# A change to a kernel

A Trainium2 kernel in raw Bass. Each change is traced through the code before it is run; then its result is given, and at the end why.

## The inputs

From the reference program:

~~~python
D_MODEL = 1024
BATCH = 1
SEQ = 512
DEPTH = 2
MIX_WIDTH = D_MODEL
MLA_WIDTH = D_MODEL // 2
SGU_WIDTH = D_MODEL // 4
POOL_WIDTH = D_MODEL // 4
MLA_HEADS = 4
V_HEAD = MLA_WIDTH // MLA_HEADS
QK_NOPE = 64
QK_ROPE = 32
QK_HEAD = QK_NOPE + QK_ROPE
Q_LORA = D_MODEL // 4
KV_LORA = D_MODEL // 8
ROPE_THETA = 10000.0
Q_BLOCK = 128
SGU_HEADS = 4
SGU_HEAD_DIM = SGU_WIDTH // SGU_HEADS
CHUNK = 128
POOL_WINDOWS = (2, 4, 8, 16)
POOL_GROUPS = len(POOL_WINDOWS)
POOL_GROUP_DIM = POOL_WIDTH // POOL_GROUPS
IN_WIDTH = Q_LORA + KV_LORA + QK_ROPE + 2 * SGU_WIDTH + POOL_WIDTH
FFN_HIDDEN = -(-8 * D_MODEL // (3 * 256)) * 256
EPS = 1e-6
N_MIXERS = 3
PLE_DIM = 256
D_FF = 4 * D_MODEL
RMS_EPS = 1e-6
SC_WIDTH = 3
ATTN_HEAD_DIM = 128
ATTN_HEADS_PER_GROUP = D_MODEL // ATTN_HEAD_DIM
DILATED_PATTERNS = ((128, 1), (512, 4), (2048, 16))
N_ATTN_GROUPS = len(DILATED_PATTERNS)
ROPE_THETA_2 = 500000.0
ROPE_DIM = ATTN_HEAD_DIM // 4
D_RNN = 1280
N_LRU_BLOCKS = 10
def setup_inputs(seed=0):
    out = dict(first_inputs(seed))
    for name, value in second_inputs(seed + 1).items():
        if name != "x":
            out[name + "_2"] = value
    return out
def setup_inputs(seed=0):
    import zlib
    import numpy as np
    out = dict(_drawn_inputs(seed))
    spreads = {}
    factors = {'g_mix_norm': 3.517,
     'g_q_lat': 8.0,
     'g_kv_lat': 4.245,
     'g_q_head': 7.304,
     'g_k_head': 7.752,
     'g_sgu_v': 46.781,
     'b_spatial': 34.461,
     'g_out_mla': 19.668,
     'g_out_sgu': 25.855,
     'g_out_pool': 30.512,
     'g_ffn_norm': 6.238,
     'norm_ple_2': 64.0,
     'norm_mix_2': 8.0,
     'norm_mlp_2': 8.0,
     'attn_w_qkv_2': 8.0,
     'attn_w_o_2': 8.0,
     'ple_w_gate_2': 3.58}
    for name, (base, spread) in spreads.items():
        noise = np.random.default_rng([zlib.crc32(name.encode()), seed]).standard_normal(out[name].shape)
        drawn = base * np.exp(spread * noise) if base else spread * noise
        out[name] = __import__('jax').numpy.asarray(drawn.astype(out[name].dtype))
    for name, factor in factors.items():
        out[name] = (out[name] * factor).astype(out[name].dtype)
    return out
~~~

## The kernel

This version passes the check below. Parts that the changes do not touch are left out, as marked.

~~~python
import math
from contextlib import ExitStack, contextmanager
import numpy as np
import concourse.bass as bass
from concourse import mybir
F32 = mybir.dt.float32
F32R = mybir.dt.float32r
BF16 = mybir.dt.bfloat16
I32 = mybir.dt.int32
ACT = mybir.ActivationFunctionType
ALU = mybir.AluOpType
P = 128
# ... lines 13 to 16 left out
NOPE, QK_HEAD, V_HEAD, HEADS = 64, 96, 128, 4
# ... lines 18 to 23 left out
BLOCKS = 16
SLAB = BLOCKS * P
EPS = 1e-6
MASKED = -1e30
TOK = T // P
LOW_PIECES = 4
HALF = T // 2
LAST_TILES = [(m, slice(0, T), m) for m in range(6)] + \
    [(m, slice(h * HALF, (h + 1) * HALF), (6 if h == 0 else 0) + m - 6) for h in range(2) for m in (6, 7)]
COLUMNS = [("mix_norm", 16), ("ffn_norm", 16), ("q_lat", 4), ("kv_lat", 2), ("q_head", 2), ("k_head", 2), ("k_nope", 2), ("q_nope", 2),
           ("out_mla", 8), ("out_sgu", 4), ("out_pool", 4), ("pool_scale", 4),
           ("norm_mix_2", 16), ("norm_mlp_2", 16), ("norm_ple_2", 16), ("norm_final", 8), ("conv", 24),
           ("eps", 1), ("half_pi", 1), ("inv_freq", 1), ("sign", 1)]
COLUMN_AT = {name: sum(n for _, n in COLUMNS[:i]) for i, (name, _) in enumerate(COLUMNS)}
N_COLUMNS = sum(n for _, n in COLUMNS)
KINDS = {
    "mix":   dict(slabs=10, tiles=19, drains=(7, 6, 8, 8, 14, 12, 14, 12), hidden=0, squares=16, sums=4),
    "ffn":   dict(slabs=33, tiles=29, drains=(12, 12, 12, 12, 1, 1, 1, 2), hidden=22, squares=8, sums=1),
    "conv":  dict(slabs=16, tiles=16, drains=(5, 5, 5, 5, 5, 5, 1, 2), hidden=8, squares=8, sums=1),
    "mlp":   dict(slabs=32, tiles=30, drains=(10, 10, 10, 10, 2, 2, 2, 3), hidden=32, squares=8, sums=1),
    "ple":   dict(slabs=5, tiles=11, drains=(2, 2, 2, 2, 2, 2, 2, 3), hidden=0, squares=8, sums=1),
    "attn":  dict(slabs=40, tiles=46, drains=(13, 13, 13, 13, 7, 7, 8, 8), hidden=0, squares=8, sums=1),
    "final": dict(slabs=0, tiles=0, drains=(0, 0, 0, 0, 0, 0, 0, 1), hidden=0, squares=8, sums=1),
}
ORDER = [("mix", 0, "mix_norm"), ("ffn", 0, "ffn_norm"), ("mix", 1, "mix_norm"), ("ffn", 1, "ffn_norm"),
# ... lines 49 to 51 left out
class Phase:
    def __init__(self, kind, layer, gain, before):
        self.kind, self.layer = kind, layer
        self.gain = COLUMN_AT[gain] + layer * DT
        self.slab = before.slab + KINDS[before.kind]["slabs"] if before else 0
        self.tile = before.tile + KINDS[before.kind]["tiles"] if before else 0
        self.hidden = before.hidden + KINDS[before.kind]["hidden"] if before else 0
        self.norm = before.norm + 1 if before else 0
        self.squares = before.squares + KINDS[before.kind]["squares"] if before else 0
        self.sums = before.sums + KINDS[before.kind]["sums"] if before else 0
        self.from_psum = before is not None and before.kind != "ple"
        self.added_up = before.added_up + (DT if before.from_psum else 0) if before else 0
        self.drain = [a + b for a, b in zip(before.drain, KINDS[before.kind]["drains"])] if before else [0] * 8
# ... lines 65 to 113 left out
def build(nc, a):
    ctx = ExitStack()
    with ctx:
# ... lines 117 to 148 left out
        with ExitStack() as s:
            qk1 = sb("qk1", [P, 2 * HEADS, T], F32, s)
            vt1 = sb("v_tok1", [P, TOK, HEADS * V_HEAD], F32, s)
            lath = sb("lat_high", [P, 3, T], F32R, s)
            latl = sb("lat_low", [P, 3, T], F32R, s)
# ... lines 154 to 170 left out
            nar = sb("token_cols", [P, 232], F32, s)
            areas = [nar]
# ... lines 173 to 210 left out
        def mean_of(b):
            return nar[:, 56 + 4 * b:60 + 4 * b]
        def root_of(b):
            return nar[:, 16 + 4 * b:20 + 4 * b]
        ps = ctx.enter_context(nc.psum_tensor("psum", [P, 8, T], F32))
# ... lines 216 to 220 left out
        drained = [sem(f"drained{b}") for b in range(8)]
# ... lines 222 to 320 left out
            return p.slab + KINDS[p.kind]["slabs"] - 4, p.tile + KINDS[p.kind]["tiles"] - 4
# ... lines 322 to 324 left out
            s, t = p.slab + KINDS[p.kind]["slabs"], p.tile + KINDS[p.kind]["tiles"] - (DT - 1)
            return [(tile_done, t + m + 1) for m in range(DT - 1)] + [(slab_done, s)]
        def turned_count(p, r):
            return p.drain[6 + r % 2] + (5 if r % 2 == 0 else 3) + r // 2 + 1
# ... lines 329 to 390 left out
        def _(pool):
# ... lines 392 to 456 left out
            def windows(p):
                tt = pool.tensor_tensor
                for f in range(2):
                    chain(pool.memset(pin[:, f, 0:16], 0.0))
                    n = T + 16
                    pool.wait_ge(drained[2 + f], p.drain[2 + f] + 3)
# ... lines 463 to 482 left out
            def branch_sum(p, n):
                pool.wait_ge(squares_ready, p.squares + DT + 2 * (n + 1))
                pool.wait_ge(summed, p.sums + n + 1)
# ... lines 486 to 566 left out
        def _(pe):
            def triple(out, wa, wb, ra, rb, start, stop):
                pe.matmul(out, wa, ra, start=start, stop=False)
                pe.matmul(out, wa, rb, start=False, stop=False)
                return pe.matmul(out, wb, ra, start=False, stop=stop)
            def blk(s, b):
                return wh[:, s, b * P:(b + 1) * P], wl[:, s, b * P:(b + 1) * P]
            def tiles(t):
# ... lines 575 to 578 left out
            def take(p, b):
                at_least(pe, drained[b], p.drain[b] + used[b])
                used[b] += 1
            def start_phase(p):
                used[:] = [0] * 8
            sums = [0, 0]
            def rms_sum(p):
# ... lines 586 to 588 left out
                pe.wait_ge(squares_added, sums[0])
                pe.matmul(ps[:, 7, :], ones[:], W[:, ACC, :], start=True, stop=True).then_inc(summed, 1)
            def token_sum(p, b, tiles):
# ... lines 592 to 594 left out
                pe.wait_ge(squares_added, sums[0])
# ... lines 596 to 598 left out
            def busy_work(b, n):
                for _ in range(n):
                    pe.matmul(ps[:, b, :], xh[:, 0, 0:P], xh[:, 0, :], start=True, stop=True)
# ... lines 602 to 672 left out
            def up(p, j0, slabs, opening):
# ... lines 674 to 678 left out
                base = [p.drain[b] + used[b] for b in range(4)]
# ... lines 680 to 687 left out
            def out_projection(p, rh, rl, part_ready):
                j0 = KINDS[p.kind]["slabs"] - 4
                pe.wait_ge(slab_split, p.slab + j0 + 1)
                for ks in (range(0, 6), range(6, 8)):
                    for m in range(2):
                        if ks[0] == 0:
                            take(p, m)
                        for k in ks:
                            if m == 0:
                                part_ready(k)
                            last = triple(ps[:, m, :], *blk((p.slab + j0) % 2, 2 * k + m), rh[k], rl[k], k == 0, k == 7)
# ... lines 699 to 702 left out
            def ffn(p):
                up(p, 0, FFN_TILES, True)
                down(p, FFN_TILES, FFN_TILES // 2, hh1, hl1, p.hidden)
            def mlp(p):
                for half in range(2):
                    up(p, 16 * half, 8, half == 0)
                    down(p, 16 * half + 8, 8, hh2, hl2, p.hidden + 16 * half)
            def conv(p):
# ... lines 711 to 713 left out
                base = [p.drain[b] + used[b] for b in range(6)]
                s0 = p.slab + 6
                for j in range(6):
                    s = s0 + j
                    pe.wait_ge(slab_split, s + 1)
                    slab_two_tiles(s % 2, (2 * (j % 3), 2 * (j % 3) + 1), lambda b: take(p, b), x_high, x_low_part)
                out_projection(p, tiles(hh2), tiles(hl2), lambda k: pe.wait_ge(hidden_low, p.hidden + k + 1))
            def half_sum(h, squares):
                pe.wait_ge(squares_added, sums[0] + squares)
# ... lines 723 to 731 left out
            def last_gates(p):
                s = (p.slab + 4) % 2
                for n, (m, part, b) in enumerate(LAST_TILES[6:]):
                    take(p, b)
                    for k in range(8):
                        if (n, k) == (3, 5):
                            take(p, 2)
                            half_sum(0, 8)
                        last = triple(ps[:, b, part], *blk(s, 2 * k + m - 6), xh[:, k, part], xl[:, k, part], k == 0, k == 7)
                    last.then_inc(last_tile_done, 1)
                half_turn(0)
            def ple(p):
# ... lines 744 to 746 left out
                for m in range(8):
                    take(p, m)
                    for kk in range(2):
                        last = triple(ps[:, m, :], *blk(s, 8 * kk + m), ph[:, kk, :], pl[:, kk, :], kk == 0, kk == 1)
                    last.then_inc(tile_done if m < 7 else slab_done, 1)
                for j in range(4):
                    pe.wait_ge(slab_split, p.slab + 2 + j)
                    if j == 0:
                        take(p, 0)
                        take(p, 1)
                        for k in range(8):
                            pe.wait_ge(x_low, 8 * p.norm + k + 1)
                            for m in range(2):
                                last = triple(ps[:, m, :], *blk((p.slab + 1) % 2, 2 * k + m), xh[:, k, :], xl[:, k, :],
# ... lines 761 to 768 left out
                    for m in range(2):
                        take(p, 2 * j + m)
                        for k in range(8):
                            last = triple(ps[:, 2 * j + m, :], *blk((p.slab + 1 + j) % 2, 2 * k + m), xh[:, k, :], xl[:, k, :],
                                          k == 0, k == 7)
                        last.then_inc(tile_done if m == 0 else slab_done, 1)
            def turn_rstd(p, b):
                take(p, b)
# ... lines 777 to 781 left out
            def turn_rstd_twice(p, b):
                take(p, b)
# ... lines 784 to 814 left out
            def mix(p):
# ... lines 816 to 826 left out
                for c in range(TOK):
                    if c % 2 == 0:
                        take(p, 4 + c // 2)
                    out = ps[:, 4 + c // 2, (c % 2) * 256:(c % 2) * 256 + 256]
                    for k in range(8):
                        if c == 1 and k % 3 == 0:
                            if k == 0:
                                take(p, 6)
# ... lines 835 to 837 left out
                        last = triple(out, ha, la, hb, lb, k == 0, k == 7)
# ... lines 839 to 844 left out
                for j in range(3):
                    take(p, j % 2)
                    for kk in range(2):
                        last = triple(ps[:, j % 2, :], *blk(s, 2 * j + kk), lath[:, kk, :], latl[:, kk, :], kk == 0, kk == 1)
                    last.then_inc(tile_done, 1)
                    if j == 1:
                        take(p, 6)
                    if j >= 1:
                        heads_sum(j - 1)
                for j in range(HEADS // 2):
                    take(p, 2 + j)
                    triple(ps[:, 2 + j, :], *blk(s, 8 + j), lath[:, 2, :], latl[:, 2, :], True, True).then_inc(tile_done, 1)
                    if j == 0:
                        heads_sum(2)
                for c in range(TOK):
                    take(p, 4 + c % 2)
                    triple(ps[:, 4 + c % 2, :], lath[:, 2, c * P:(c + 1) * P], latl[:, 2, c * P:(c + 1) * P],
                           wh[:, s, 12 * P:16 * P], wl[:, s, 12 * P:16 * P], True, True) \
                        .then_inc(tile_done if c < 3 else slab_done, 1)
                    if c in (0, 2):
                        paired_sum(c // 2)
                def input_steps(j, steps):
                    slab = s0 + 4 if j >= 2 else s0 + 5
                    for k in steps:
                        if k == 0:
                            if j % 2 == 0:
                                pe.wait_ge(slab_split, slab + 1)
                            take(p, j)
                        last = triple(ps[:, j, :], *blk(slab % 2, 2 * k + j % 2), xh[:, k, :], xl[:, k, :], k == 0, k == 7)
                        if k == 7:
                            last.then_inc(tile_done if j % 2 == 0 else slab_done, 1)
                def spread(h):
                    b = 7 - h % 2
                    pe.wait_ge(factors_ready, L * HEADS + h + 1)
                    take(p, b)
# ... lines 880 to 887 left out
                def gate_products():
                    pe.wait_ge(sgu_norm, L + 1)
                    for f in range(2):
                        take(p, 2 + f)
# ... lines 892 to 897 left out
                def pool_products():
                    for f in range(2):
                        take(p, 2 + f)
                        pe.wait_ge(pool_ready, 2 * L + f + 1)
                        for e in range(2):
                            last = pe.matmul(ps[64 * e:64 * e + 64, 2 + f, :], wpool[64 * e:64 * e + 64, f, :],
                                             pin[64 * e:64 * e + 64, f, 16:], start=True, stop=True)
                        last.then_inc(z_done, 1)
                between = {5: pool_products, 7: gate_products, 11: lambda: token_sum(p, 2, 2), 13: lambda: spread_norm(p, 2, 6),
                           14: lambda: token_sum(p, 3, 2)}
                u_pairs = {0: (0, 0), 1: (0, 2), 2: (0, 4), 3: (0, 6), 4: (1, 0), 5: (1, 2), 6: (1, 4), 8: (1, 6)}
                def values(h):
                    r = TOK * h + TOK - 1
                    pe.wait_ge(drained[6 + r % 2], turned_count(p, r))
                    take(p, h % 2)
                    for kb in range(TOK):
                        last = pe.matmul(ps[:, h % 2, kb * P:], vt1[:, kb, h * V_HEAD:(h + 1) * V_HEAD],
                                         pt1[:, kb, kb * P:], start=kb == 0, stop=kb == TOK - 1)
                    last.then_inc(values_done, 1)
                steps = HEADS * TOK
                for t in range(steps + 2):
                    if t < steps:
                        h, i = divmod(t, TOK)
                        b = 4 + t % 2
                        if i == 0:
                            pe.wait_ge(head_ready, L * HEADS + h + 1)
                            fed = 7 - h % 2
                            pe.wait_ge(drained[fed], p.drain[fed] + (2 if fed == 7 else 4) + h // 2)
                        take(p, b)
# ... lines 927 to 930 left out
                    if t in u_pairs:
                        j, k = u_pairs[t]
                        input_steps(j, (k, k + 1))
                    if t in between:
                        between[t]()
                    if t >= 2:
                        r = t - 2
                        h, i = divmod(r, TOK)
                        b = 6 + r % 2
                        take(p, b)
                        busy_work(b, {10: 5, 14: 7}.get(r, 0))
                        pe.wait_ge(probs_ready, L * steps + r + 1)
                        for kb in range(i + 1):
                            last = pe.transpose(ps[:, b, kb * P:(kb + 1) * P], W[:, r % 3, kb * P:(kb + 1) * P], ident[:])
                        last.then_inc(probs_turned, 1)
                def out_part(m, parts):
                    if parts[0] == 6:
                        if m % 2 == 0:
                            pe.wait_ge(slab_split, s0 + 7 + m // 2)
                        take(p, m)
                    for k in parts:
                        last = triple(ps[:, m, :], *blk((s0 + 6 + m // 2) % 2, 2 * k + m % 2), mix_high[k], mix_low[k], k == 6, k == 3)
# ... lines 953 to 972 left out
                for m in (4, 5):
                    take(p, m)
                for k in range(8):
                    if k % 2 == 0:
                        pe.wait_ge(third_split, LOW_PIECES * L + k // 2 + 1)
                    for m in (4, 5):
                        last = triple(ps[:, m, :], *blk((s0 + 8) % 2, 2 * k + m - 4), mix_high[k], mix_low[k], k == 0, k == 7)
# ... lines 980 to 1039 left out
            def attn(p):
                s0 = p.slab
                def half_slab(slab, m, rh, rl, ks, ready=None):
                    for k in ks:
                        if ready is not None and m == 0:
                            ready(k)
                        last = triple(ps[:, m, :], *blk(slab % 2, 2 * k + m), rh[k], rl[k], k == 0, k == 7)
# ... lines 1047 to 1062 left out
                for batch in range(2):
# ... lines 1064 to 1070 left out
                    base = [p.drain[b] + used[b] for b in range(4)]
# ... lines 1072 to 1079 left out
                    for g in range(GROUPS):
                        for half in range(2):
                            if (g, half) == (2, 1):
                                pe.wait_ge(head_ready, MIX_HEADS + 24 * (batch + 1))
                                for b in range(4):
                                    pe.wait_ge(drained[b], p.drain[b] + used[b])
# ... lines 1086 to 1089 left out
                            for c in range(TOK):
# ... lines 1091 to 1093 left out
                                if half == 0:
                                    take(p, 4 + c)
# ... lines 1096 to 1100 left out
                                for k in range(4):
# ... lines 1102 to 1106 left out
                                    last = triple(ps[:, 4 + c, :], la, lb, wh[:, s % 2, k * 512:(k + 1) * 512],
# ... lines 1108 to 1111 left out
                    for j in range(BATCH_HEADS):
                        H = H0 + j
                        if j < BATCH_HEADS - 1:
# ... lines 1115 to 1122 left out
                            if j == 0:
                                for b in (4, 5):
                                    pe.wait_ge(drained[b], p.drain[b] + used[b])
# ... lines 1126 to 1128 left out
                            if j == 0:
                                for b in (6, 7):
                                    pe.wait_ge(drained[b], p.drain[b] + used[b])
# ... lines 1132 to 1179 left out
        def _(act):
# ... lines 1181 to 1202 left out
            def root(b, n, rows=P):
                state["sums"] += 1
                act.wait_ge(summed, state["sums"])
                at_least(act, rstd_ready, state["roots"])
                state["roots"] += 1
                act.activation(W[0:rows, ROOT, :], ps[0:rows, b, :], ACT.Sqrt, scale=1.0 / n,
# ... lines 1209 to 1213 left out
            def open_first(p):
                for m in range(DT):
                    act.wait_ge(*x_ready(p, None, m))
                    if m % 2:
                        at_least(act, x_low, m - 3)
                        act.activation(ps[:, 6 + m // 2 % 2, :], x[:, m, :], ACT.Copy, scale=gcol(p.gain + m)).then_inc(x_gained, 1)
                    act.activation(xh[:, m, :], x[:, m, :], ACT.Copy, scale=gcol(p.gain + m)).then_inc(x_scaled, 1)
# ... lines 1221 to 1226 left out
            def open_norm(p, before, first_square):
                for m in range(DT):
                    act.wait_ge(*x_ready(p, before, m))
                    act.activation(xh[:, m, :], x[:, m, :], ACT.Copy, scale=gcol(p.gain + m)).then_inc(x_scaled, 1)
                    if m >= first_square:
                        norm_square(p, m)
            def keep_sum(p, before, m):
                act.wait_ge(*x_ready(p, before, m))
                src, order = summed_tile(p, before, m)
                act.activation(x[:, m, :], ps[:, m, :], ACT.Copy)
                act.activation(order(high_of(p, m)), src, ACT.Copy, scale=gcol(p.gain + m)).then_inc(x_scaled, 1)
# ... lines 1238 to 1250 left out
            def split_tile(dst, src, scale=1.0):
                act.activation(dst, src, ACT.Copy, scale=scale).then_inc(split_high, 1)
            def ffn(p):
                def pair(i, f0):
                    for m in range(2):
                        act.wait_ge(drained[m], i + (p.drain[m] + 1))
                        act.activation(W[:, 4 + m, :], W[:, m, :], ACT.Silu).then_inc(act_fn, 1)
                    for m in range(2):
                        act.wait_ge(product_ready, i * 2 + (p.hidden + m + 1))
                        act.activation(f0(m), W[:, 6 + m, :], ACT.Copy).then_inc(hidden_high, 1)
# ... lines 1261 to 1263 left out
            def mlp(p):
                if p.kind == "mlp":
                    load_p(p)
                for half in range(2):
                    h0 = p.hidden + 16 * half
                    with act.Fori(0, 8) as i:
                        for m in range(2):
                            act.wait_ge(product_ready, i * 2 + (h0 + m + 1))
                            act.activation(hh2[:, bass.ds(i * 2 + m, 1), :].rearrange("p a t -> p (a t)"),
                                           W[:, 6 + m, :], ACT.Copy).then_inc(hidden_high, 1)
# ... lines 1274 to 1278 left out
            def conv(p):
                for f in range(DT):
                    act.wait_ge(product_ready, p.hidden + f + 1)
                    act.activation(hh2[:, f, :], W[:, 6 + f % 2, :], ACT.Copy).then_inc(hidden_high, 1)
            def ple_projection(p):
                for m in range(DT):
                    act.wait_ge(*((tile_done, p.tile + m + 1) if m < 7 else (slab_done, p.slab + 1)))
                    act.activation(pj[:, m, :], ps[:, m, :], ACT.Copy).then_inc(drained[m], 1)
            def second_deviation():
                act.wait_ge(half_summed, 2)
                act.activation(stat[:, 4:6], ps[:, 3, 0:2], ACT.Sqrt, scale=1.0 / D, bias=col("eps")).then_inc(half_root, 1)
# ... lines 1290 to 1328 left out
            def narrow_root(p, k, dst, src, n):
                act.wait_ge(var_ready, 3 * p.layer + k)
                act.activation(dst, src, ACT.Sqrt, scale=1.0 / n, bias=col("eps")).then_inc(var_root, 1)
            def mix(p):
# ... lines 1333 to 1336 left out
                for j in range(3):
# ... lines 1338 to 1340 left out
                    split_tile(lath[:, j, :], ps[:, j, :], scale=gcol(gain))
# ... lines 1342 to 1345 left out
                act.activation(kr[rot, :], ps[rot, 3, :], ACT.Copy, scale=cols[rot, COLUMN_AT["k_head"] + L:COLUMN_AT["k_head"] + L + 1]) \
# ... lines 1347 to 1349 left out
                for c in range(TOK):
                    if c % 2 == 0:
                        act.wait_ge(*((tile_done, p.tile + 4) if c < 2 else (slab_done, p.slab + 3)))
                    ins = act.activation(W[:, 5, 0:256], ps[:, 4 + c // 2, (c % 2) * 256:(c % 2) * 256 + 256], ACT.Square,
                                         accum_out=nar[:, 64 + c:65 + c])
# ... lines 1355 to 1358 left out
                narrow_root(p, 1, nar[:, 32:40], nar[:, 24:32], Q_LORA)
                narrow_root(p, 2, nar[:, 72:76], nar[:, 68:72], 256)
                t0 = p.tile + 5
                for j in range(3):
                    act.wait_ge(tile_done, t0 + j + 1)
                    narrow_square(ps[:, j % 2, :], every)
                    if j == 1:
                        gain = COLUMN_AT["q_nope"] + L
                        for e in range(2):
                            half = slice(NOPE * e, NOPE * (e + 1))
                            ins = act.activation(qk1[0:NOPE, 2 * (1 + e), :], ps[half, 1, :], ACT.Copy, scale=cols[half, gain:gain + 1])
                        ins.then_inc(drained[1], 1)
                    else:
                        act.activation(qk1[:, 0 if j == 0 else 6, :], ps[:, 0, :], ACT.Copy, scale=gcol(COLUMN_AT["q_head"] + L)) \
                            .then_inc(drained[0], 1)
                for j in range(HEADS // 2):
# ... lines 1375 to 1377 left out
                    for e in range(2):
                        half = slice(NOPE * e, NOPE * (e + 1))
                        ins = act.activation(qk1[0:NOPE, 2 * (2 * j + e) + 1, :], ps[half, 2 + j, :], ACT.Copy,
                                             scale=cols[half, gain:gain + 1])
                    ins.then_inc(drained[2 + j], 1)
                act.wait_ge(cols_ready, 2 * L + 1)
                for c in range(TOK):
                    act.wait_ge(*((tile_done, t0 + 5 + c + 1) if c < 3 else (slab_done, p.slab + 4)))
                    act.activation(vt1[:, c, :], ps[:, 4 + c % 2, :], ACT.Copy, scale=nar[:, 52 + c:53 + c]).then_inc(drained[4 + c % 2], 1)
                narrow_root(p, 3, nar[:, 120:152], nar[:, 88:120], QK_HEAD)
                def gate_squares():
                    act.wait_ge(gate_ready, L * 2 + 2)
                    square_tiles([u[:, 0, :], u[:, 1, :]])
                def pool_scaled():
                    for f in range(2):
                        act.wait_ge(z_done, L * 4 + 1 + f)
                        act.activation(po[:, f, :], ps[:, 2 + f, :], ACT.Copy, scale=col("pool_scale", 2 * L + f)) \
                            .then_inc(drained[2 + f], 1)
                    for f in range(2):
                        act.wait_ge(drained[2 + f], p.drain[2 + f] + 4)
                        square_tiles([po[:, f, :]])
                def pool_split():
                    split_after(p, 3, mix_high[6:8], [po[:, 0, :], po[:, 1, :]])
                between = {6: pool_scaled, 12: gate_squares, 14: pool_split}
                steps = HEADS * TOK
                for t in range(steps + 2):
                    if t < steps:
                        h, i = divmod(t, TOK)
                        n = (i + 1) * P
                        act.wait_ge(max_ready, L * steps + t + 1)
                        act.activation(W[:, t % 3, 0:n], W[:, t % 3, 0:n], ACT.Exp, scale=nar[:, 184 + t:185 + t],
                                       bias=stat[:, t % 3:t % 3 + 1], accum_out=stat[:, 3 + t % 3:4 + t % 3]) \
                            .then_inc(exp_ready, 1)
                    if t >= 2:
# ... lines 1412 to 1416 left out
                        act.activation(pt1[:, 0:i + 1, i * P:(i + 1) * P],
                                       ps[:, 6 + r % 2, 0:(i + 1) * P].rearrange("p (k q) -> p k q", q=P), ACT.Copy) \
                            .then_inc(drained[6 + r % 2], 1)
                        if i == 1 and h >= 1:
                            o_copy(p, h - 1)
                    if t in between:
                        between[t]()
                for h in range(HEADS - 1):
                    act.wait_ge(drained[h % 2], p.drain[h % 2] + 4 - h % 2 + h // 2 + 1)
                    square_tiles([o1[:, h, :]])
                o_copy(p, HEADS - 1)
                act.wait_ge(drained[1], p.drain[1] + 5)
                square_tiles([o1[:, HEADS - 1, :]])
                split_after(p, 5, mix_high[4:6], [u[:, 0, :], u[:, 1, :]])
                state["sums"] += 3
                split_after(p, 7, mix_high[0:4], [o1[:, h, :] for h in range(HEADS)])
            def o_copy(p, h):
                act.wait_ge(values_done, p.layer * HEADS + h + 1)
                act.activation(o1[:, h, :], ps[:, h % 2, :], ACT.Copy).then_inc(drained[h % 2], 1)
# ... lines 1436 to 1439 left out
            def attn(p):
                act.wait_ge(phase_landed, state["landed"])
                act.activation(mask2[:], mask_landing[:, 0:4 * P], ACT.Copy).then_inc(mask_ready, 1)
                act.activation(turn[:], mask_landing[:, 4 * P:], ACT.Copy).then_inc(mask_ready, 1)
                act.wait_ge(mask_ready, 2)
                def exponential(H, n):
# ... lines 1446 to 1450 left out
                    act.activation(tile, tile, ACT.Exp, scale=-1.0, bias=stat_of[:, 0:1], accum_out=stat_of[:, 1:2]).then_inc(tile_exp, 1)
# ... lines 1452 to 1454 left out
                def copy_turned(H, k):
# ... lines 1456 to 1458 left out
                    act.activation(pt2[:, k, 0:w], ps[:, 4 + k % 2, 0:w], ACT.Copy).then_inc(pair_copied[k], 1)
                for batch in range(2):
# ... lines 1461 to 1463 left out
                    for g in range(GROUPS):
# ... lines 1465 to 1467 left out
                        for c in range(TOK):
# ... lines 1469 to 1471 left out
                            if batch == 0:
                                act.wait_ge(drained[6], p.drain[6] + 1)
# ... lines 1474 to 1476 left out
                            act.activation(v2(g, c), ps[:, 4 + c, :], ACT.Copy, scale=stat[:, at:at + 1]).then_inc(drained[4 + c], 1)
# ... lines 1478 to 1496 left out
            def tables():
# ... lines 1498 to 1500 left out
                step(act.activation(rope[:, 0, :], W[:, 7, :], ACT.Sin, scale=-1.0, bias=col("half_pi")))
            act.wait_ge(const_landed, 16)
            programs = dict(mix=mix, ffn=ffn, conv=conv, mlp=mlp, ple=ple_gate, attn=attn)
# ... lines 1504 to 1522 left out
        def _(dve):
            step = Chain(dve, dve_step)
            tt = dve.tensor_tensor
            state = dict(sq=0, added=0, sums=0, roots=0, acc_sum=0)
# ... lines 1527 to 1538 left out
            def reciprocal(dst):
                state["sums"] += 1
# ... lines 1541 to 1543 left out
            def open_first(p):
# ... lines 1545 to 1561 left out
                state["acc_sum"] = state["sums"] + 1
            def open_norm(p, first):
# ... lines 1564 to 1571 left out
                state["acc_sum"] = state["sums"] + 1
# ... lines 1573 to 1592 left out
            def open_psum_norm(p, before):
# ... lines 1594 to 1602 left out
                state["acc_sum"] = state["sums"] + 1
                if p.kind != "ple":
                    finish_norm(p)
            def finish_norm(p):
                dve.wait_ge(drained[7], p.drain[7] + (2 if p.kind == "ple" else 1))
                reciprocal(rstd[:])
            def ffn(p):
                with dve.Fori(0, FFN_TILES // 2) as i:
# ... lines 1611 to 1613 left out
                    for m in range(2):
                        dve.wait_ge(*[(tile_done, i * 2 + (p.tile + 2)), (slab_done, i * 2 + (p.slab + 2))][m])
                        tt(W[:, 2 + m, :], ps[:, 2 + m, :], rstd[:], ALU.mult).then_inc(drained[2 + m], 1)
                        dve.wait_ge(drained[2 + m], i + (p.drain[2 + m] + 1))
                        dve.wait_ge(act_fn, i * 2 + (p.layer * FFN_TILES + m + 1))
                        tt(W[:, 6 + m, :], W[:, 2 + m, :], W[:, 4 + m, :], ALU.mult).then_inc(product_ready, 1)
                    for m in range(2):
                        dve.wait_ge(hidden_high, i * 2 + (p.hidden + m + 1))
# ... lines 1622 to 1624 left out
            def mlp(p):
# ... lines 1626 to 1628 left out
                for half in range(2):
                    h0, t0, s0 = p.hidden + 16 * half, p.tile + 15 * half, p.slab + 16 * half
                    d0 = [p.drain[b] + 5 * half for b in range(4)]
# ... lines 1632 to 1648 left out
            def conv(p):
# ... lines 1650 to 1655 left out
                for j in range(DT // 2):
# ... lines 1657 to 1659 left out
                    for m in range(2):
                        f = 2 * j + m
                        arrived(j, 1, m)
                        dve.wait_ge(drained[m], p.drain[m] + j + 1)
                        tt(cx[:, 2:2 + T], ps[:, 2 + m, :], W[:, m, :], ALU.mult).then_inc(drained[2 + m], 1)
                        dve.wait_ge(drained[2 + m], p.drain[2 + m] + j + 1)
# ... lines 1666 to 1670 left out
                    for m in range(2):
# ... lines 1672 to 1674 left out
                        dve.wait_ge(drained[4 + m], p.drain[4 + m] + j + 1)
                        dve.sem_inc(product_ready, 1)
                        dve.wait_ge(hidden_high, p.hidden + f + 1)
# ... lines 1678 to 1767 left out
            def columns_of_rstd(p, b, dst):
# ... lines 1769 to 1771 left out
                dve.wait_ge(drained[b], p.drain[b] + 1)
# ... lines 1773 to 1776 left out
            def mix(p):
                L = p.layer
                sb0 = split_base_mix(p)
                d = p.drain
                r, r2 = nar[:, 0:4], nar[:, 4:8]
# ... lines 1782 to 1785 left out
                def low_of_latent(j):
                    gain = COLUMN_AT["q_lat"] + 2 * L + j if j < 2 else COLUMN_AT["kv_lat"] + L
                    dve.wait_ge(split_high, sb0 + j + 1)
                    dve.scalar_tensor_tensor(out=latl[:, j, :], in0=ps[:, j, :], scalar=gcol(gain), in1=lath[:, j, :].bitcast(F32),
# ... lines 1790 to 1809 left out
                sl = nar[:, 8:24]
                dve.tensor_copy(sl, ps[:, 6, 0:16]).then_inc(drained[6], 1)
                dve.wait_ge(drained[6], d[6] + 2)
                step(tt(nar[:, 24:28], sl[:, 0:4], sl[:, 4:8], ALU.add))
                step(tt(nar[:, 24:28], nar[:, 24:28], r2, ALU.mult))
                dve.scalar_tensor_tensor(out=nar[:, 28:32], in0=sl[:, 8:12], scalar=float(Q_LORA // KV_LORA), in1=r2,
# ... lines 1816 to 1818 left out
                tt(nar[:, 68:72], nar[:, 64:68], r2, ALU.mult).then_inc(var_ready, 1)
                dve.wait_ge(var_root, 3 * L + 1)
                step(dve.reciprocal(nar[:, 40:48], nar[:, 32:40]))
                for e in range(2):
                    tt(nar[:, 48 + 4 * e:52 + 4 * e], nar[:, 40 + 4 * e:44 + 4 * e], r, ALU.mult).then_inc(cols_ready, 1) \
                        if e else step(tt(nar[:, 48:52], nar[:, 40:44], r, ALU.mult))
                dve.wait_ge(cols_ready, 2 * L + 1)
                step(tt(nar[:, 56:64], nar[:, 48:56], nar[:, 48:56], ALU.mult))
                dve.wait_ge(var_root, 3 * L + 2)
                step(dve.reciprocal(nar[:, 76:80], nar[:, 72:76]))
                step(tt(nar[:, 80:84], nar[:, 76:80], r, ALU.mult))
                dve.wait_ge(phase_landed, 16 * MIX_LOADS * (L + 1))
                for c in range(TOK):
                    b = 4 + c // 2
                    ins = dve.scalar_tensor_tensor(out=vs[:, c, :], in0=ps[:, b, (c % 2) * 256:(c % 2) * 256 + 256],
                                                   scalar=nar[:, 80 + c:81 + c], in1=gsv[:], op0=ALU.mult, op1=ALU.mult)
# ... lines 1835 to 1845 left out
                step(dve.tensor_copy(nar[:, 92:100], ps[:, 6, 32:40]))
                step(tt(ps[:, 6, 4:12], ps[:, 6, 4:12], nar[:, 92:100], ALU.add))
                step(tt(by_head(nar[:, 88:104]), by_head(ps[:, 6, 0:16]), over_heads(nar[:, 56:60]), ALU.mult))
                tt(by_head(nar[:, 104:120]), by_head(ps[:, 6, 16:32]), over_heads(nar[:, 60:64]), ALU.mult).then_inc(drained[6], 1)
                dve.wait_ge(drained[6], d[6] + 3)
                tt(by_head(nar[:, 104:120]), by_head(nar[:, 104:120]), over_heads(sl[:, 12:16]), ALU.add).then_inc(var_ready, 1)
                dve.wait_ge(var_root, 3 * L + 3)
                step(dve.reciprocal(nar[:, 152:184], nar[:, 120:152]))
                dve.scalar_tensor_tensor(out=by_head(nar[:, 184:200]), in0=by_head(nar[:, 152:168]), scalar=QK_HEAD ** -0.5,
                                         in1=over_heads(nar[:, 48:52]), op0=ALU.mult, op1=ALU.mult).then_inc(cols_ready, 1)
                step(tt(by_head(nar[:, 200:216]), by_head(nar[:, 168:184]), over_heads(nar[:, 52:56]), ALU.mult))
                step(tt(by_head(nar[:, 216:232]), by_head(nar[:, 168:184]), over_heads(r), ALU.mult))
                for h in range(HEADS):
                    rep = pt1[:, h, 0:TOK * QK_HEAD].rearrange("p (c m) -> p c m", m=QK_HEAD)
                    for lo, hi, at in ((0, NOPE, 200), (NOPE, QK_HEAD, 216)):
                        src = nar[:, at + 4 * h:at + 4 * h + 4].rearrange("p (c a) -> p c a", a=1).to_broadcast([P, TOK, hi - lo])
# ... lines 1862 to 1868 left out
                    dve.wait_ge(factors_spread, L * HEADS + h + 1)
                    tt(qk1[0:QK_HEAD, 2 * h + 1, :], qk1[0:QK_HEAD, 2 * h + 1, :], ps[0:QK_HEAD, b, :], ALU.mult) \
                        .then_inc(drained[b], 1)
                def u_input(j):
                    dve.wait_ge(*tile_end((p.slab + 5, p.tile + 14), j))
                    tt(u[:, j, :], ps[:, j, :], rstd[:], ALU.mult).then_inc(drained[j], 1)
                def gate(f):
                    dve.wait_ge(drained[f], d[f] + 4 - f)
                    dve.wait_ge(z_done, L * 4 + f + 3)
                    z = ps[:, 2 + f, :].rearrange("p (c q) -> p c q", q=P)
                    step(tt(z, z, bsp[:, f:f + 1, :].to_broadcast([P, TOK, P]), ALU.add))
                    tt(u[:, f, :], ps[:, 2 + f, :], u[:, f, :], ALU.mult).then_inc(gate_ready, 1)
                    dve.wait_ge(gate_ready, 2 * L + f + 1)
                    dve.sem_inc(drained[2 + f], 1)
                def branch_sums():
                    state["sq"] += 4
                    state["added"] += 4
                def mean_square(b, n):
                    state["sums"] += 1
                    dve.wait_ge(summed, state["sums"])
                    dve.tensor_scalar(mean_of(b), ps[:, b, 0:TOK], 1.0 / n, EPS, ALU.mult, ALU.add).then_inc(mean_ready, 1)
                    dve.wait_ge(mean_ready, 3 * L + b - 1)
                    dve.sem_inc(drained[b], 1)
                def scale_out(b, tiles, gain):
                    dve.wait_ge(norm_spread, 3 * L + b - 1)
                    for n, tile in enumerate(tiles):
                        apply(tile, gain + n, ps[:, b, :]).then_inc(scaled, 1)
                    state["scaled"] += len(tiles)
# ... lines 1897 to 1899 left out
                def low_out(first, k0, tiles):
                    for n, tile in enumerate(tiles):
                        k = k0 + n
                        dve.wait_ge(split_high, sb0 + first + n + 1)
                        tt(mix_low[k], tile, mix_high[k].bitcast(F32), ALU.subtract).then_inc(split_low, 1)
                def pools_scaled():
                    scale_out(2, pools, COLUMN_AT["out_pool"] + 2 * L)
                    free_bank(2)
                gates, pools, heads = [u[:, 0, :], u[:, 1, :]], [po[:, 0, :], po[:, 1, :]], [o1[:, h, :] for h in range(HEADS)]
                state["scaled"] = DT * L
                between = {5: lambda: u_input(0), 9: lambda: u_input(1), 10: lambda: gate(0), 11: lambda: gate(1),
                           12: lambda: mean_square(2, 256), 14: pools_scaled}
                steps = HEADS * TOK
                for t in range(steps + 1):
                    if t < steps:
                        i = t % TOK
                        n = (i + 1) * P
                        dve.wait_ge(scores_done, L * steps + t + 1)
                        if t >= 3:
                            dve.wait_ge(probs_turned, L * steps + t - 2)
                        mx = stat[:, 20 + t % 2:21 + t % 2]
                        dve.tensor_tensor_reduce(out=W[:, t % 3, 0:n], in0=ps[:, 4 + t % 2, 0:n], in1=diag[:, T - n:T], scale=1.0,
                                                 scalar=-3e38, op0=ALU.add, op1=ALU.max, accum_out=mx).then_inc(drained[4 + t % 2], 1)
                        dve.wait_ge(drained[4 + t % 2], d[4 + t % 2] + 3 + t // 2 + 1)
                        dve.tensor_scalar(stat[:, t % 3:t % 3 + 1], mx, nar[:, 184 + t:185 + t], -1.0, ALU.mult, ALU.mult) \
                            .then_inc(max_ready, 1)
                    if t in between:
                        between[t]()
                    if t >= 1:
                        q = t - 1
                        n = (q % TOK + 1) * P
# ... lines 1931 to 1935 left out
                mean_square(3, 256)
                state["acc_sum"] = state["sums"]
# ... lines 1938 to 1942 left out
                state["acc_sum"] = state["sums"] + 1
                low_out(5, 4, gates)
                mean_square(4, 512)
# ... lines 1946 to 1948 left out
            def attn(p):
                d = p.drain
# ... lines 1951 to 1954 left out
                natural = dict(i=TOK, j=32)
# ... lines 1956 to 1977 left out
                def mask_tile(H, n):
# ... lines 1979 to 1985 left out
                    dve.tensor_tensor_reduce(out=probs[:, H % 2, at:at + w], in0=ps[:, k, at - PAIR_AT[k]:at - PAIR_AT[k] + w],
                                             in1=mask2[:, mask_at:mask_at + w], scale=1.0, scalar=3e38,
# ... lines 1988 to 2080 left out
            programs = dict(mix=mix, ffn=ffn, conv=conv, mlp=mlp, ple=ple, attn=attn)
            before = None
            for p in PHASES:
# ... lines 2084 to 2087 left out
                elif before.kind == "ple":
# ... lines 2089 to 2091 left out
                    state["acc_sum"] = state["sums"] + 1
# ... lines 2093 to 2106 left out
def weight_stream(i):
    out = []
    block1 = []
    for l in range(2):
        w = i["w_in"][l]
        q, kv, r = Q_LORA, Q_LORA + KV_LORA, Q_LORA + KV_LORA + ROPE
        mix = [slab_of_two(w[:, 0:q]),
# ... lines 2114 to 2152 left out
def columns(i):
    def tiles(v):
# ... lines 2155 to 2189 left out
    return dict(ident=np.eye(P, dtype=np.float32), tri=(q <= k).astype(np.float32), inv_count=inv_count, diag=diag, mask2=mask2)
# ... lines 2191 to 2211 left out
~~~

## The check

Each version is built for the chip and then run in the instruction-level simulator with its race detector on. The run must end, and the outputs must be finite and agree with the reference within bounds. A version can fail by a data race, a semaphore race, a deadlock, NaN or inf, wrong values, a read of memory that it has not written, or a refusal by the build. The simulator fills memory that was never written with NaN and refuses most reads of bytes that still belong to an earlier tile. The race detector takes semaphore waits and drains, with what follows from them, as order. Queue order serves between TensorE's matmuls and transposes, except in the row-tile case below; on another engine it does not order a compute instruction's write after an earlier compute instruction's read, whatever the distance. It also counts as data races, when nothing orders them, two engines on one PSUM bank and 32-partition quadrant, reads included; two matmuls from different row tiles of one tiling mode into one bank and quadrant; and two Pool instructions in which different Q7 cores both read or both write the same 16 partitions, the cores being counted from each operand's start partition. A wait on an engine's compute instruction covers its earlier compute instructions. Most reads of SBUF or PSUM bytes last written under another tensor's name are refused, padding included.

## Change 1, to the kernel above

~~~diff
--- before.py
+++ after.py
@@ -905,7 +905,7 @@
                         last.then_inc(z_done, 1)
                 between = {5: pool_products, 7: gate_products, 11: lambda: token_sum(p, 2, 2), 13: lambda: spread_norm(p, 2, 6),
                            14: lambda: token_sum(p, 3, 2)}
-                u_pairs = {0: (0, 0), 1: (0, 2), 2: (0, 4), 3: (0, 6), 4: (1, 0), 5: (1, 2), 6: (1, 4), 8: (1, 6)}
+                u_pairs = {0: (0, 0), 1: (0, 2), 2: (0, 4), 3: (0, 6), 4: (1, 0), 5: (1, 2), 8: (1, 4), 12: (1, 6)}
                 def values(h):
                     r = TOK * h + TOK - 1
                     pe.wait_ge(drained[6 + r % 2], turned_count(p, r))
@@ -938,7 +938,7 @@
                         h, i = divmod(r, TOK)
                         b = 6 + r % 2
                         take(p, b)
-                        busy_work(b, {10: 5, 14: 7}.get(r, 0))
+                        busy_work(b, 7 if r == 14 else 0)
                         pe.wait_ge(probs_ready, L * steps + r + 1)
                         for kb in range(i + 1):
                             last = pe.transpose(ps[:, b, kb * P:(kb + 1) * P], W[:, r % 3, kb * P:(kb + 1) * P], ident[:])
@@ -1398,7 +1398,7 @@
                         square_tiles([po[:, f, :]])
                 def pool_split():
                     split_after(p, 3, mix_high[6:8], [po[:, 0, :], po[:, 1, :]])
-                between = {6: pool_scaled, 12: gate_squares, 14: pool_split}
+                between = {6: pool_scaled, 13: gate_squares, 14: pool_split}
                 steps = HEADS * TOK
                 for t in range(steps + 2):
                     if t < steps:
@@ -1880,6 +1880,9 @@
                     tt(u[:, f, :], ps[:, 2 + f, :], u[:, f, :], ALU.mult).then_inc(gate_ready, 1)
                     dve.wait_ge(gate_ready, 2 * L + f + 1)
                     dve.sem_inc(drained[2 + f], 1)
+                def second_gate():
+                    u_input(1)
+                    gate(1)
                 def branch_sums():
                     state["sq"] += 4
                     state["added"] += 4
@@ -1907,8 +1910,8 @@
                     free_bank(2)
                 gates, pools, heads = [u[:, 0, :], u[:, 1, :]], [po[:, 0, :], po[:, 1, :]], [o1[:, h, :] for h in range(HEADS)]
                 state["scaled"] = DT * L
-                between = {5: lambda: u_input(0), 9: lambda: u_input(1), 10: lambda: gate(0), 11: lambda: gate(1),
-                           12: lambda: mean_square(2, 256), 14: pools_scaled}
+                between = {5: lambda: u_input(0), 10: lambda: gate(0), 12: lambda: mean_square(2, 256),
+                           13: second_gate, 14: pools_scaled}
                 steps = HEADS * TOK
                 for t in range(steps + 1):
                     if t < steps:
~~~

### Trace

1. The hunks in order.
 - PE `u_pairs`: input tile j=1 (bank 1, slab s0+5) now runs k 4,5 at t=8 and k 6,7 at t=12. The t=6 and old t=8 entries go.
 - PE `busy_work`: the five dummy matmuls at r=10 go; r=14 keeps seven.
 - ACT `between`: `gate_squares` moves from t=12 to t=13.
 - DVE: new `second_gate` is `u_input(1)` then `gate(1)`, touching bank 1, bank 3, u[:,1], `drained[1]`, `drained[3]` and `gate_ready`.
 - DVE `between`: `u_input(1)` leaves t=9 and `gate(1)` leaves t=11. Both run at t=13.

2. Bank 1, producer side. `input_steps(1, (0, 1))` runs at PE t=4 and, at k == 0, calls `take(p, j)`. This waits for the previous drain and does `used[b] += 1`. Later matmuls accumulate in the same bank: t=5 gives k 2,3, t=8 gives k 4,5, t=12 gives k 6,7. At k == 7, `last.then_inc(tile_done if j % 2 == 0 else slab_done, 1)` signals slab_done. So bank 1 holds an open accumulation from t=4 to t=12, where it formerly ended at t=8.

3. Bank 1, consumer side. `u_input(1)` does `dve.wait_ge(*tile_end((p.slab + 5, p.tile + 14), j))` and then `.then_inc(drained[j], 1)`. Earlier bank 1 drains in the mix phase are the latent j=1 and the q head j=1, so this is the third. That agrees with `gate(1)` waiting `d[1] + 4 - 1` = d[1]+3. The third drain now comes only in DVE trip 13, after trip 13's score reduction, which waits `scores_done` for t=13.

4. Which other code needs bank 1 in between? `values(h)` does `take(p, h % 2)` and writes `ps[:, h % 2, kb * P:]`. So `values(1)` uses bank 1, and its take requires d[1]+3, the drain from `u_input(1)`. The question is the PE trip in which `values(1)` stands.

5. Bounds on that trip. `values(1)` has r = 7 and waits for ACT's copy of turned tile 7. That copy is in ACT trip 9 and needs the transposes of r=7, issued at the end of PE trip 9. Hence `values(1)` stands no earlier than PE trip 10. On ACT, `if i == 1 and h >= 1: o_copy(p, h - 1)` gives `o_copy(1)` at r=9, ACT trip 11, and it waits `values_done` L*4+2. ACT cannot run the exponential of t=12 before it.

6. What is printed about the call? None of the shown loop lines calls `values`. The loop after `between[t]()` is printed whole to `probs_turned`, and `out_part` follows it. So the in-loop calls must be among left-out lines 927 to 930, after `take(p, b)` of the scores and before `if t in u_pairs`. The exact condition is not printed. In a given trip, `values` therefore precedes `input_steps`.

7. Case trip 10, the first the bounds allow (h=0 at 6, h=1 at 10, h=2 at 14). In the passing code tile 1 ends at PE trip 8 and is drained in DVE trip 9, so bank 1 is free exactly for trip 10. In the new code PE reaches trip 10 with used[1]=3 and waits for drained[1] = d[1]+3. That needs DVE trip 13, which needs slab_done from PE trip 12. PE is in order and stands in trip 10. DVE stops at the missing scores of t=11, and ACT stops for its inputs. This is a cycle.

8. Cases 11 and 12. At trip 11 PE blocks the same way. At trip 12, lines 927 to 930 come before `input_steps(1, (6, 7))`, so the block remains. Is there a later trip that would not block? At trip 13 the scores of 13 are issued first, tile 1 is finished, and DVE 13 can proceed if `probs_turned` L*16+11 is there, the r=10 transposes of PE trip 12. So trip 13 or 14 would escape, with ACT waiting in `o_copy(1)` at trip 11 meanwhile. ACT has already issued exponential 11 and copied r=9, so PE could still reach 14. Later than that PE would need ACT's copy of r=10, and even the passing code would hang.

9. So trips 10 to 14 are possible and 10 to 12 hang. The printed placement points to the early ones. `o_copy(1)` in ACT trip 11 makes sense directly after a `values(1)` of PE trip 10 or 11; a call at 13 would hold ACT's pipeline for two trips. The old schedule also hurried tile 1 out by DVE trip 9 although `gate(1)` did not need it until trip 11, which fits a bank 1 wanted at PE trip 10.

10. The remaining hunks. `gate(1)` at DVE 13 waits `z_done` L*4+4 from `gate_products` at PE 7, which has run. `gate_squares` at ACT 13 waits `gate_ready` 2L+2, met by DVE 13; DVE 13 reaches `second_gate` before its q=12 work, so ACT 13 is not awaited there. `token_sum(p, 3, 2)` at PE 14 follows those squares. No cycle from these alone.

11. Could the late matmuls of t=12 read xh after it is overwritten? Whether `mix_high[6:8]` shares memory with xh is not printed. `pool_split` is at ACT 14, behind `gate_squares`, whose `gate_ready` follows `u_input(1)` and thus the finished tile. That orders it either way.

12. `mean_square(2, 256)` at DVE 12 precedes `gate(1)` now. It waits `summed` from `token_sum(p, 2, 2)` at PE 11 on bank 2 and does not depend on gate 1; its `drained[2]` follows `gate(0)` at trip 10. Removing busy work only drops writes into bank 6 that the r=10 transposes overwrite with start; no semaphore goes with it.

13. Weighing. The accounting by `take` keeps any bank 1 conflict from being a race, so the fault appears as waiting: `values(1)` needs bank 1 back before PE trip 12 completes the tile still in it. Only an unseen call at trip 13 or 14 would avoid this. The forecast is a hang in the first mix layer.

Verdict before the run: it deadlocks (chance of passing: 13 in 100).

### Result

The version deadlocked.

~~~text
DeadlockException: Deadlock detected!
simulate(): machine quiescent with 21 timeline(s) still parked — deadlock:
  Core 0: PE waits for ACT, ACT waits for PE.
  The program has branches, so an instruction said to be still to come may never run.
  Core 0: PE is stuck at I-1348 (Matmult, kernel.py:914): drained1 (Sem107) is 2 and must be >= 3. ACT I-8866 (Activation, kernel.py:1435) would add 1, but comes 4 instructions after I-8859, where ACT is stuck; 43 more instructions would add to it.
  Core 0: ACT is stuck at I-8859 (EventSemaphore, just before kernel.py:1417): probs_turned (Sem190) is 8 and must be >= 9. PE I-1354 (Matmult, kernel.py:944) would add 1, but comes 5 instructions after I-1348, where PE is stuck; 23 more instructions would add to it.
  Core 0: DVE is stuck at I-10388 (EventSemaphore, just before kernel.py:1924): scores_done (Sem186) is 11 and must be >= 12. PE I-1356 (Matmult, kernel.py:927) would add 1, but comes 6 instructions after I-1348, where PE is stuck; 20 more instructions would add to it.
  Core 0: SP is stuck at I-13040 (FusedRegOps, just before kernel.py:382): slab_split (Sem103) is 7 and must be >= 8. PL I-332 (TensorTensor, kernel.py:423) would a
~~~

## Trying a fix

Step 7 holds. PE line 914 is `values(1)` in trip 10, wanting `drained1` 3 with 2 present; ACT lacks `probs_turned` 9, DVE `scores_done` 12. Moving (1, 6) and `u_input(1)` late did it. Finish tile 1 by PE trip 9, drain it in DVE trip 9, keep `gate(1)` at 13.

~~~diff
--- before.py
+++ after.py
@@ -906,5 +906,5 @@
                 between = {5: pool_products, 7: gate_products, 11: lambda: token_sum(p, 2, 2), 13: lambda: spread_norm(p, 2, 6),
                            14: lambda: token_sum(p, 3, 2)}
-                u_pairs = {0: (0, 0), 1: (0, 2), 2: (0, 4), 3: (0, 6), 4: (1, 0), 5: (1, 2), 8: (1, 4), 12: (1, 6)}
+                u_pairs = {0: (0, 0), 1: (0, 2), 2: (0, 4), 3: (0, 6), 4: (1, 0), 5: (1, 2), 8: (1, 4), 9: (1, 6)}
                 def values(h):
                     r = TOK * h + TOK - 1
@@ -1881,7 +1881,4 @@
                     dve.wait_ge(gate_ready, 2 * L + f + 1)
                     dve.sem_inc(drained[2 + f], 1)
-                def second_gate():
-                    u_input(1)
-                    gate(1)
                 def branch_sums():
                     state["sq"] += 4
@@ -1911,6 +1908,6 @@
                 gates, pools, heads = [u[:, 0, :], u[:, 1, :]], [po[:, 0, :], po[:, 1, :]], [o1[:, h, :] for h in range(HEADS)]
                 state["scaled"] = DT * L
-                between = {5: lambda: u_input(0), 10: lambda: gate(0), 12: lambda: mean_square(2, 256),
-                           13: second_gate, 14: pools_scaled}
+                between = {5: lambda: u_input(0), 9: lambda: u_input(1), 10: lambda: gate(0), 12: lambda: mean_square(2, 256),
+                           13: lambda: gate(1), 14: pools_scaled}
                 steps = HEADS * TOK
                 for t in range(steps + 1):
~~~

PE trip 9 signals `slab_done` before trip 10, and DVE trip 9 then raises `drained[1]` to `d[1] + 3`, needing no later scores. Counts stay the same. The main risk is the late `gate_squares`: if Pool, in unprinted lines, must add those squares before serving `spread_norm(p, 2, 6)`, PE trip 13 would block ahead of the transposes that ACT trip 13 awaits. The natural order avoids that, so a pass is more likely. Chance of passing: 77 in 100.

The patched version passed the check.

The passing run confirms that ending tile 1 in PE trip 9 and draining it in DVE trip 9 cures the hang; the patched version was not run on a chip. It gives up matmuls at t=12 and the joined `second_gate`, but keeps the late `gate(1)` and `gate_squares` and the dropped dummies, proven only together. The forecast's "natural order" of Pool's work was a guess at left-out lines; the run shows no block there.

## Why change 1 failed

The rule comes from the code: `take` waits for every earlier drain of its bank, so a tile's last matmuls must not lie behind a later take of that bank on the same in-order queue. Before the change, `8: (1, 6)` and `u_input(1)` at DVE trip 9 freed bank 1 before the take in `values(1)`.

A chip would hang too (not run): the Trainium skill's page on debugging hangs lists unsatisfiable semaphore waits as a cause.

The trace in hindsight. Step 7 decided it, and it holds.

Steps 6 to 9 rested on left-out lines for the call's trip. Step 5 bounded it from below at 10, step 9 argued for 10 or 11, and the result settles 10. The escape at trip 13 or 14 in step 8 did not apply.

The failing run stopped before the late gate work of steps 10 and 12. The patched version passed with `gate(1)` and `gate_squares` at 13 and without the five dummy matmuls, which bears out their closing for these hunks together. One clause of step 12 is false: the dummies write all 512 columns of bank 6, while the r=10 transposes overwrite only the first 384 (`range(i + 1)` with i = 2). Dropping them is harmless there because ACT copies only `0:(i + 1) * P` of that bank. The `xh` reads of t=12 in step 11 were tested by neither run, since the patched version reads them at t=9.

To carry over. When an accumulation is stretched over more trips of an in-order TensorE loop, list every other take of its PSUM bank between the first matmul and the drain; one that needs this drain and precedes the last matmul on that queue waits for itself. The same holds if the drain waits, directly or through its engine's earlier work, for anything issued behind that take: `u_input(1)` left in DVE trip 13, behind the scores of t=13, would hang even with the matmuls ended in PE trip 9.
